# A change to a kernel

A Trainium2 kernel in Tile for eight cores. Each change is traced through the code before it is run; then its result is given, and at the end why.

## The inputs

From the reference program:

~~~python
D_MODEL = 1024
BATCH = 1
SEQ = 256
DEPTH = 2
CTX_LEN = 256
GRID_W = 64
N_Q_HEADS = 8
N_KV_HEADS = 2
HEAD_DIM = 64
ATTN_WIDTH = N_Q_HEADS * HEAD_DIM
KV_WIDTH = N_KV_HEADS * HEAD_DIM
Q_BLOCK = 128
ROPE_THETA = 10000.0
LRU_WIDTH = 512
LRU_BLOCKS = 8
LRU_BLOCK = LRU_WIDTH // LRU_BLOCKS
CONV_WIDTH = 4
LRU_C = 8.0
N_DIRS = 2
MIX_WIDTH = ATTN_WIDTH + LRU_WIDTH
IN_WIDTH = ATTN_WIDTH + 2 * KV_WIDTH + 2 * LRU_WIDTH
N_EXPERTS = 16
N_EXPERT_GROUPS = 4
EXPERTS_PER_GROUP = N_EXPERTS // N_EXPERT_GROUPS
TOP_K = 2
D_EXPERT = 512
N_MOD = 6
NORM_EPS = 1e-6
kernel_name = "hybrid_gqa_rglru_grouped_moe_dit"
_drawn_inputs = setup_float32
def setup_float32(seed: int = 0) -> dict:
    key = jax.random.key(0)
    ks = jax.random.split(key, 32)
    f32 = jnp.float32
    D = D_MODEL
    def nrm(k, shape, scale):
        return jax.random.normal(k, shape, f32) * scale
    a_pow = jax.random.uniform(ks[16], (DEPTH, N_DIRS, LRU_WIDTH), f32, minval=0.9, maxval=0.999)
    a_base = a_pow ** (1.0 / LRU_C)
    lru_lambda = jnp.log(a_base) - jnp.log1p(-a_base)
    return {
        "x": nrm(ks[0], (BATCH, SEQ, D), 1.0),
        "c": nrm(ks[1], (BATCH, D), 1.0),
        "ctx": nrm(ks[2], (BATCH, CTX_LEN, D), 1.0),
        "c_ctx": nrm(ks[3], (D,), 1.0),
        "ada_w": nrm(ks[4], (DEPTH, D, N_MOD * D), 0.5 * D ** -0.5),
        "ada_b": nrm(ks[5], (DEPTH, N_MOD * D), 0.02),
        "norm1_g": 1.0 + nrm(ks[6], (DEPTH, D), 0.02),
        "w_in": nrm(ks[7], (DEPTH, D, IN_WIDTH), D ** -0.5),
        "q_norm_g": 1.0 + nrm(ks[8], (DEPTH, HEAD_DIM), 0.02),
        "k_norm_g": 1.0 + nrm(ks[9], (DEPTH, HEAD_DIM), 0.02),
        "conv_w": nrm(ks[10], (DEPTH, CONV_WIDTH, LRU_WIDTH), CONV_WIDTH ** -0.5),
        "conv_b": nrm(ks[11], (DEPTH, LRU_WIDTH), 0.02),
        "lru_wa": nrm(ks[12], (DEPTH, N_DIRS, LRU_BLOCKS, LRU_BLOCK, LRU_BLOCK), LRU_BLOCK ** -0.5),
        "lru_ba": nrm(ks[13], (DEPTH, N_DIRS, LRU_WIDTH), 0.1),
        "lru_wx": nrm(ks[14], (DEPTH, N_DIRS, LRU_BLOCKS, LRU_BLOCK, LRU_BLOCK), LRU_BLOCK ** -0.5),
        "lru_bx": nrm(ks[15], (DEPTH, N_DIRS, LRU_WIDTH), 0.1),
        "lru_lambda": lru_lambda,
        "attn_out_g": 1.0 + nrm(ks[17], (DEPTH, ATTN_WIDTH), 0.02),
        "lru_out_g": 1.0 + nrm(ks[18], (DEPTH, LRU_WIDTH), 0.02),
        "w_out": nrm(ks[19], (DEPTH, MIX_WIDTH, D), MIX_WIDTH ** -0.5),
        "norm2_g": 1.0 + nrm(ks[20], (DEPTH, D), 0.02),
        "router_w": nrm(ks[21], (D, N_EXPERTS), D ** -0.5),
        "router_b": nrm(ks[22], (N_EXPERTS,), 0.01),
        "exp_w_gate": nrm(ks[23], (DEPTH, N_EXPERTS, D, D_EXPERT), D ** -0.5),
        "exp_w_up": nrm(ks[24], (DEPTH, N_EXPERTS, D, D_EXPERT), D ** -0.5),
        "exp_w_down": nrm(ks[25], (DEPTH, N_EXPERTS, D_EXPERT, D), D_EXPERT ** -0.5),
        "final_g": 1.0 + nrm(ks[26], (D,), 0.02),
    }
def setup_float32(seed=0):
    import zlib
    import numpy as np
    out = dict(_drawn_inputs(seed))
    spreads = {}
    factors = {'q_norm_g': 4.987,
     'k_norm_g': 3.853,
     'lru_ba': 8.0,
     'attn_out_g': 2.997,
     'lru_out_g': 4.079,
     'final_g': 2.777}
    for name, (base, spread) in spreads.items():
        noise = np.random.default_rng([zlib.crc32(name.encode()), seed]).standard_normal(out[name].shape)
        drawn = base * np.exp(spread * noise) if base else spread * noise
        out[name] = __import__('jax').numpy.asarray(drawn.astype(out[name].dtype))
    for name, factor in factors.items():
        out[name] = (out[name] * factor).astype(out[name].dtype)
    return out
def setup_inputs():
    return {k: jnp.asarray(v).astype(jnp.bfloat16) for k, v in setup_float32(0).items()}
~~~

## The kernel

This version passes the check below. Parts that the changes do not touch are left out, as marked.

~~~python
import numpy as np
from concourse import mybir
import concourse.bass as bass
BF = mybir.dt.bfloat16
F16 = mybir.dt.float16
F32 = mybir.dt.float32
U32 = mybir.dt.uint32
A = mybir.AluOpType
AF = mybir.ActivationFunctionType
X = mybir.AxisListType.X
CORES = [list(range(8))]
ALL = ("core_a", "core_b", "hbm")
EPS = 1e-6
LNEXP = "natural_log_exp_and_others"
def input_shard_spec():
    return {
        "c": (None, ALL),
        "c_ctx": (ALL,),
        "ada_w": (None, ALL, None),
        "conv_w": (None, None, ALL),
        "conv_b": (None, ALL),
        "lru_wa": (None, None, ALL, None, None),
# ... lines 23 to 44 left out
def kernel(tc, ins, outs):
    nc = tc.nc
    V, S, G, PE, SP = nc.vector, nc.scalar, nc.gpsimd, nc.tensor, nc.sync
# ... lines 48 to 60 left out
    ET = mybir.EngineType
    SYNC = mybir.DependencyInfo(mybir.DependencyClass.Sync, mybir.DependencyReason.DATA)
    def after(dma, *marks):
        for m in marks:
            tc.add_manual_dep(dma.ins, m.ins.name, SYNC, reason="pacing of a bulk load")
        return dma
# ... lines 67 to 73 left out
    ):
        def ps(shape=(128, 512), dt=F32):
            return PS.tile(list(shape), dt, name="ps", tag="ps")
        def warm(n, rows=None):
            pw = ps()
            for i in range(n):
                PE.matmul(pw[:], lhsT=idb, rhs=ada0[:, 0:512], start=True, stop=True)
        crow = C.tile([2, 128], BF, name="crow")
        cb16 = C.tile([128, 256], BF, name="cb16")
        idb = cb16[:, 0:128]
        bdt = cb16[:, 128:256]
        ada0 = W.tile([128, 2048], BF, name="ada0")
        xt = B.tile([128, 4, 1024], BF, name="xt", tag="hT")
        p1 = C.tile([128, 128], BF, name="p1")
        p2 = C.tile([42, 128], BF, name="p2")
        V.memset(p2[:], 0.0)
        SP.dma_start(out=cb16[:], in_=c_b16[:, :])
        S.dma_start(out=crow[1:2, :], in_=ins["c"][:, :])
        SP.dma_start(out=crow[0:1, :], in_=ins["c_ctx"][:].rearrange("(o n) -> o n", o=1))
        SP.dma_start(out=ada0[:], in_=ins["ada_w"][0, :, 0:2048])
        p3 = C.tile([2, 128], BF, name="p3")
        SP.dma_start(out=xt[:, 0:2], in_=ins["ctx"][0].rearrange("(t p) d -> p t d", p=128))
        SP.dma_start(out=xt[:, 2:4], in_=ins["x"][0].rearrange("(t p) d -> p t d", p=128))
        S.dma_start(out=p1[0:96, :], in_=ins["ada_b"].rearrange("l (b p) -> (l b) p", p=128))
        S.dma_start(out=p1[96:112, :], in_=ins["norm1_g"].rearrange("l (b p) -> (l b) p", p=128))
        S.dma_start(out=p1[112:128, :], in_=ins["norm2_g"].rearrange("l (b p) -> (l b) p", p=128))
        G.dma_start(out=p3[:], in_=ins["lru_lambda"].rearrange("l d p -> l (d p)"))
        def load_win(l, cols=range(5), w=None, marks=()):
            if w is None:
                w = W.tile([128, 8, 5, 64], BF, name=f"win{l}", tag="win", bufs=2)
            src = ins["w_in"][l].rearrange("(k p) c -> p k c", p=128)
            offs = [pid * 64, kv * 64 + 512, kv * 64 + 640, pid * 64 + 768, pid * 64 + 1280]
            for i in cols:
                after(SP.dma_start(out=w[:, :, i, :], in_=src[:, :, bass.ds(offs[i], 64)]), *marks)
            return w
        rows = C.tile([1, 272], BF, name="rows")
        rows3 = rows[:, 0:256].rearrange("o (l a p) -> o l a p", l=2, a=2)
        G.dma_start(out=rows3[:, :, 0], in_=ins["q_norm_g"][:, :].unsqueeze(0))
        G.dma_start(out=rows3[:, :, 1], in_=ins["k_norm_g"][:, :].unsqueeze(0))
        G.dma_start(out=rows[:, 256:272], in_=ins["router_b"].rearrange("(o n) -> o n", o=1))
        G.dma_start(out=p2[32:40, 0:64], in_=ins["conv_w"].rearrange("l j p -> (l j) p"))
        G.dma_start(out=p2[40:42, 0:64], in_=ins["conv_b"][:, :])
        cf32 = C.tile([128, 280], F32, name="cf32")
        rope = cf32[:, 0:256].rearrange("p (a b c) -> p a b c", a=2, b=2)
        iot = cf32[:, 256:272]
        grp8 = cf32[:, 272:280]
        def load_ada(l, *marks):
            n = 4096 if l == 0 else 6144
            w = W.tile([128, 6144], BF, name=f"ada{l}r", tag="adar")
            for o in range(0, n, 2048):
                after(SP.dma_start(out=w[:, o:o + 2048], in_=ins["ada_w"][l, :, 6144 - n + o:6144 - n + o + 2048]), *marks)
            return w
        def load_wout(l, *marks):
            w = W.tile([128, 8, 1024], BF, name="wout", tag="wout")
            for h in range(2):
                after(SP.dma_start(out=w[h * 64:h * 64 + 64],
                                   in_=ins["w_out"][l, h * 512:h * 512 + 512, :].rearrange("(r p) c -> p r c", p=64)), *marks)
            return w
        def load_w(key, nm, l, e, *marks, w=None, ks=slice(0, 8)):
            if w is None:
                w = W.tile([128, 8, 512], BF, name=nm + str(e), tag=nm + str(e))
            after(SP.dma_start(out=w[:, ks], in_=ins[key][l, e].rearrange("(k p) c -> p k c", p=128)[:, ks]), *marks)
            return w
        def load_up(l, e, *marks):
            return [load_w("exp_w_gate", "wg", l, e, *marks), load_w("exp_w_up", "wu", l, e, *marks)]
        def load_down(l, e, *marks):
            w = W.tile([128, 4, 1024], BF, name="wd" + str(e), tag="wd" + str(e))
            after(SP.dma_start(out=w[:], in_=ins["exp_w_down"][l, e].rearrange("(k p) c -> p k c", p=128)), *marks)
            return w
        S.preload_act_table_set("exp_and_others")
        pc = ps((128, 2), BF)
        PE.transpose(pc[:], crow[:], idb[0:2, 0:2])
        cT = C.tile([128, 2], F32, name="cT")
        V.tensor_copy(cT[:], pc[:])
        th = T.tile([128, 2], F32, name="th")
        S.activation(th[:], cT[:], AF.Tanh, scale=0.5)
        S.preload_act_table_set(LNEXP)
        sp4 = C.tile([128, 2], F32, name="sp4")
        sn4 = C.tile([128, 2], F32, name="sn4")
        V.tensor_scalar(out=th[:], in0=th[:], scalar1=0.5, scalar2=0.5, op0=A.mult, op1=A.add)
        V.tensor_mul(cT[:], cT[:], th[:])
        chl = C.tile([128, 4], F16, name="chl")
        V.tensor_copy(chl[:, 0:2], cT[:])
        V.tensor_sub(chl[:, 2:4], cT[:], chl[:, 0:2])
        epst = C.tile([128, 2], F32, name="epst")
        V.memset(epst[:, 0:1], EPS)
        V.memset(epst[:, 1:2], 1e-30)
        eps = epst[:, 0:1]
        def rsqrt(out, in_, n):
            S.activation(out, in_, AF.Ln, scale=1.0 / n, bias=epst[0:in_.shape[0], 0:1])
            S.activation(out, out, AF.Exp, scale=-0.5)
        mod = C.tile([128, 2, 6, 8, 2], F32, name="mod")
        def mod_matmuls(w, nblk):
            pm = ps((128, nblk, 4))
            for i in range(nblk):
                PE.matmul(pm[:, i, :], lhsT=w[:, i * 128:i * 128 + 128], rhs=chl[:], start=True, stop=True)
            return pm
        def mod_pack(name, pm, nblk):
            hi = T.tile([128, nblk, 2], F32, name="mhi" + name, tag="mhi")
            V.tensor_copy(hi[:], pm[:, :, 0:2])
            mp = C.tile([128, nblk * 2], F32, name="mp" + name)
            mark = V.tensor_add(mp[:].rearrange("p (b s) -> p b s", s=2), hi[:], pm[:, :, 2:4])
            return mp, mark
        def mod_gather(name, mp, nblk):
            mr = T.tile([128, 8, nblk * 2], F32, name="mr" + name, tag="mr")
            with tc.collective(replica_groups=CORES, shared_outs=[mr[:]], sems=1) as cc:
                inc = cc.remote_dma_broadcast_einops(mr[:], mp[:], remote_sem=cc.sems[0], repeat="R p f -> S p R f")
                cc.wait_inc(cc.sems[0], inc or 16, acquire=[mr[:]])
            return mr
        def mod_sum(name, mr, nblk, b0):
            ms = T.tile([128, nblk * 2], F32, name="ms" + name, tag="ms")
            V.tensor_reduce(ms[:], mr[:].rearrange("p r f -> p f r"), axis=X, op=A.add)
            dst = mod[:].rearrange("p l m b s -> p (l m b) s")[:, b0:b0 + nblk, :]
            return V.tensor_add(dst, ms[:].rearrange("p (b s) -> p b s", s=2),
                                prm[:, b0:b0 + nblk].unsqueeze(2).to_broadcast([128, nblk, 2]))
        idh = C.tile([128, 128], F16, name="idh")
        G.tensor_copy(idh[:], idb)
        onesb = C.tile([128, 128], BF, name="onesb")
        G.memset(onesb[:], 1.0)
        mpa, mark_mp = mod_pack("a", mod_matmuls(ada0, 16), 16)
        mra = mod_gather("a", mpa, 16)
        win = [load_win(0, range(5), marks=[mark_mp]), None]
        SP.dma_start(out=cf32[:], in_=c_f32[:, :])
        SP.dma_start(out=p2[0:16, 0:64], in_=ins["attn_out_g"].rearrange("l (r p) -> (l r) p", p=64))
        SP.dma_start(out=p2[0:16, 64:128], in_=ins["lru_out_g"].rearrange("l (r p) -> (l r) p", p=64))
        SP.dma_start(out=p2[16:24, :], in_=ins["final_g"].rearrange("(b p) -> b p", p=128))
        SP.dma_start(out=p2[24:26, :], in_=ins["lru_ba"].rearrange("l d p -> l (d p)"))
        SP.dma_start(out=p2[26:28, :], in_=ins["lru_bx"].rearrange("l d p -> l (d p)"))
        warm(6)
        ada_r = [load_ada(0, mark_mp), None]
        pt = ps((128, 128), BF)
        PE.transpose(pt[:], p1[:], idb[:])
        prm = C.tile([128, 128], F32, name="prm")
        pb = ps((128, 272))
        PE.matmul(pb[:], lhsT=onesb[0:1, :], rhs=rows[:, 0:272], start=True, stop=True)
        gq = C.tile([128, 272], F32, name="gq")
        plam = ps((128, 2), BF)
        PE.transpose(plam[:], p3[:], idb[0:2, 0:2])
        warm(6)
        ss4 = T.tile([128, 4], F32, name="ss4")
        def token_stats(t):
            sqx = T.tile([128, 1024], BF, name="sqx", tag="ti" if t % 2 else "tr")
            if t % 2 == 0:
                S.activation(sqx[:], xt[:, t], AF.Square, accum_out=ss4[:, t:t + 1])
            else:
                V.scalar_tensor_tensor(out=sqx[:], in0=xt[:, t], scalar=1.0, in1=xt[:, t], op0=A.mult, op1=A.mult,
                                       accum_out=ss4[:, t:t + 1])
        token_stats(0)
        token_stats(1)
        rb = C.tile([64, 16], F32, name="rb")
        token_stats(2)
        token_stats(3)
        rs4 = T.tile([128, 4], F32, name="rs4")
        rsqrt(rs4[:], ss4[:], 1024)
        V.tensor_copy(prm[:], pt[:])
        mark_e1 = mod_sum("a", mra, 16, 0)
        am0 = T.tile([128, 8, 2], F32, name="am", tag="am")
        V.scalar_tensor_tensor(out=am0[:], in0=mod[:, 0, 1], scalar=1.0,
                               in1=prm[:, 96:104].unsqueeze(2).to_broadcast([128, 8, 2]), op0=A.add, op1=A.mult)
        drs = T.tile([128, 4, 128], F16, name="drs", tag="qT")
        for t in range(2):
            V.tensor_scalar(out=drs[:, t], in0=idb, scalar1=rs4[:, t:t + 1], scalar2=None, op0=A.mult)
            S.activation(drs[:, t + 2], idb, AF.Copy, scale=rs4[:, t + 2:t + 3])
        S.copy(gq[:], pb[:])
        lr = T.tile([128, 2], F32, name="lr")
        V.tensor_scalar(out=lr[:], in0=plam[:], scalar1=-1.0, scalar2=0.0, op0=A.mult, op1=A.max)
        lt = T.tile([128, 2], F32, name="lt")
        V.tensor_scalar(out=lt[:], in0=plam[:], scalar1=-1.0, scalar2=None, op0=A.mult)
        V.tensor_tensor(out=lt[:], in0=lt[:], in1=plam[:], op=A.max)
        V.tensor_copy(p2[32:42, 64:128], p2[32:42, 0:64])
        def proj_k(l, hB, k, pqs):
            for s in (1, 0):
                for t in range(2):
                    mark = PE.matmul(pqs[s][:, t, 0:192], lhsT=hB[:, k, s, t * 128:t * 128 + 128],
                              rhs=win[l][:, k, 0:3, :].rearrange("p a b -> p (a b)"),
                              start=(k == 0 and t == 0), stop=(k == 7 and t == 1))
            return mark
        def proj_g(l, h, k, pg):
            PE.matmul(pg[:].rearrange("p s (r t) -> p s r t", t=32), lhsT=win[l][:, k, 3:5, :].rearrange("p a b -> p (a b)"),
                      rhs=h, start=(k == 0), stop=(k == 7))
        pqs0 = [ps((128, 2, 256)) for s in range(2)]
        hB0 = T.tile([128, 8, 2, 256], F16, name="hB", tag="ys")
        def normed_k(k):
            px = ps((128, 4, 128))
            for t in range(4):
                PE.matmul(px[:, t], lhsT=xt[:, t, k * 128:k * 128 + 128], rhs=drs[:, t], start=True, stop=True)
            pxs = px[:].rearrange("p (s t) c -> p s (t c)", s=2)
            for s in range(2):
                if k % 2 == 0:
                    S.activation(hB0[:, k, s], pxs[:, s], AF.Identity, scale=am0[:, k, s:s + 1], bias=mod[:, 0, 0, k, s:s + 1])
                else:
                    V.tensor_scalar(out=hB0[:, k, s], in0=pxs[:, s], scalar1=am0[:, k, s:s + 1],
                                    scalar2=mod[:, 0, 0, k, s:s + 1], op0=A.mult, op1=A.add)
        normed_k(0)
        normed_k(1)
        prm2 = C.tile([128, 42], F32, name="prm2")
        hb = C.tile([128, 4], F32, name="hb")
        dg = []
        def conv_taps(l, E, *marks):
            d = C.tile([128, 5, 128], F16, name=f"dg{l}")
            G.memset(d[:], 0.0)
            j = 32 + l * 4
            after(E.tensor_mul(d[0:64, 0:4, :], idb[0:64].unsqueeze(1).to_broadcast([64, 4, 128]),
                               prm2[0:64, j:j + 4].unsqueeze(2).to_broadcast([64, 4, 128])), *marks)
            after(E.tensor_mul(d[64:128, 1:5, :], idb[64:128].unsqueeze(1).to_broadcast([64, 4, 128]),
                               prm2[64:128, j + 3:j - 1:-1].unsqueeze(2).to_broadcast([64, 4, 128])), *marks)
            dg.append(d)
        CG, SG = [], []
        def layer_tables(l, E):
            cg = C.tile([128, 2, 2, 64], F32, name=f"cg{l}")
            sg = C.tile([128, 2, 2, 64], F32, name=f"sg{l}")
            for qk in range(2):
                o = l * 128 + qk * 64
                g = gq[:, o:o + 64]
                E.tensor_mul(cg[:, :, qk, :], rope[:, 0], g.unsqueeze(1).to_broadcast([128, 2, 64]))
                g4 = g.rearrange("p (a b c) -> p a b c", a=2, b=2)
                s4v = rope[:, 1].rearrange("p t (a b c) -> p t a b c", a=2, b=2)
                o4 = sg[:, :, qk, :].rearrange("p t (a b c) -> p t a b c", a=2, b=2)
                for t in range(2):
                    for b in range(2):
                        E.tensor_mul(o4[:, t, :, b], s4v[:, t, :, b], g4[:, :, 1 - b])
            CG.append(cg)
            SG.append(sg)
        layer_tables(0, G)
        normed_k(2)
        normed_k(3)
        for k in range(8):
            if k < 4:
                normed_k(k + 4)
            proj_k(0, hB0, k, pqs0)
            if k == 2:
                ptp2 = ps((128, 42), BF)
                PE.transpose(ptp2[:], p2[:], idb[0:42, 0:42])
        V.tensor_copy(prm2[:], ptp2[:])
        S.activation(lt[:], lt[:], AF.Exp, scale=-1.0)
        S.activation(lt[:], lt[:], AF.Ln, bias=1.0)
        conv_taps(0, G)
        V.tensor_scalar(out=hb[:], in0=prm2[:, 24:28], scalar1=0.5, scalar2=None, op0=A.mult)
        V.tensor_add(lr[:], lr[:], lt[:])
        V.tensor_scalar(out=sp4[:], in0=lr[:], scalar1=4.0, scalar2=None, op0=A.mult)
        V.tensor_scalar(out=sn4[:], in0=lr[:], scalar1=-4.0, scalar2=None, op0=A.mult)
        wax = C.tile([128, 2, 2, 128], BF, name="wax")
        G.memset(wax[:], 0.0)
        for d in range(2):
            for i, nm in enumerate(("lru_wa", "lru_wx")):
                SP.dma_start(out=wax[d * 64:d * 64 + 64, :, i, d * 64:d * 64 + 64],
                             in_=ins[nm][:, d, 0].rearrange("l p c -> p l c"))
        wout = [load_wout(0, mark_e1), None]
        xo = C.tile([64, 1024], BF, name="xo")
        SP.dma_start(out=xo[0:32, :], in_=ins["ctx"][0, bass.ds(pid * 32, 32), :])
        SP.dma_start(out=xo[32:64, :], in_=ins["x"][0, bass.ds(pid * 32, 32), :])
        rwb = C.tile([128, 8, 16], BF, name="rwb")
        SP.dma_start(out=rwb[:], in_=ins["router_w"].rearrange("(k p) e -> p k e", p=128))
        cf16 = C.tile([128, 544], F16, name="cf16")
        SP.dma_start(out=cf16[:], in_=c_f16[:, :])
        slots, tri, slotr = cf16[:, 0:256], cf16[:, 256:384], cf16[:, 384:544]
        onesh = C.tile([128, 1], F16, name="onesh")
        G.memset(onesh[:], 1.0)
        ones4 = C.tile([128, 4], F16, name="ones4")
        G.memset(ones4[:], 1.0)
        seg = C.tile([128, 8], F16, name="seg")
        G.memset(seg[:], 1.0)
        G.memset(seg[:, 4:5], 0.0)
        wgu = [[load_up(0, 0, mark_e1), [load_w("exp_w_gate", "wg", 0, 1, mark_e1, ks=slice(0, 4))]], [None, None]]
        wdn = [[None, None], [None, None]]
        outg = C.tile([128, 2, 8], BF, name="outg")
        rw = C.tile([128, 8, 16], F32, name="rw")
        xT = C.tile([128, 8, 64], F32, name="xT")
        def late_setup(mark_q):
            G.tensor_copy(outg[:], prm2[:, 0:16].rearrange("p (l r) -> p l r", l=2))
            after(G.tensor_copy(rw[:], rwb[:]), mark_q)
            V.tensor_scalar(out=rb[:], in0=iot[0:64, :], scalar1=-2.4e-7, scalar2=0.5, op0=A.mult, op1=A.add)
            V.tensor_add(rb[:], rb[:], gq[0:64, 256:272])
            px = ps((128, 8, 64), BF)
            for b in range(8):
                PE.transpose(px[:, b, :], xo[:, b * 128:(b + 1) * 128], idb[0:64, 0:64])
            S.copy(xT[:], px[:])
        def bc_mod(v, s0):
            ns = 2 - s0
            return v[:, :, s0:2].unsqueeze(3).to_broadcast([128, v.shape[1], ns, 32])
        def xview(t, s0):
            return t[:, :, s0 * 32:64].rearrange("p b (s t) -> p b s t", t=32)
        class Stats:
            def __init__(self, s0):
                self.s0, self.n = s0, 0
                self.sq = T.tile([128, 8, 64 - 32 * s0], BF, name="nsq", tag="nsq")
                self.pn = ps((128, 64 - 32 * s0))
            def add(self, b0, b1):
                S.activation(self.sq[:, b0:b1], xT[:, b0:b1, self.s0 * 32:64], AF.Square)
                for b in range(b0, b1):
                    PE.matmul(self.pn[:], lhsT=onesb[:], rhs=self.sq[:, b, :], start=(b == 0), stop=(b == 7))
        def norm_rs(st, s0):
            rs = T.tile([128, 64 - 32 * s0], F32, name="nrs", tag="nrs")
            rsqrt(rs[:], st.pn[:], 1024)
            return rs
        def modulated(l, mi, goff, s0, st, out16, outf=None):
            nt = 64 - 32 * s0
            ns = 2 - s0
            am = T.tile([128, 8, 2], F32, name="am", tag="am")
            V.scalar_tensor_tensor(out=am[:], in0=mod[:, l, mi + 1], scalar=1.0,
                                   in1=prm[:, goff + l * 8:goff + l * 8 + 8].unsqueeze(2).to_broadcast([128, 8, 2]),
                                   op0=A.add, op1=A.mult)
            hx = T.tile([128, 8, nt], F32, name="hx", tag="hx")
            bc = lambda t, b, w: t.unsqueeze(1).to_broadcast([128, 4, w])
            sl = [slice(0, 4), slice(4, 8)]
            vw = lambda t: t.rearrange("p b (s t) -> p b s t", t=32)
# ... lines 380 to 393 left out
        def allgather(name, mine, free, dt, part=128):
            ev = B.tile([part, 8, free], dt, name=name, tag=name)
            with tc.collective(replica_groups=CORES, shared_outs=[ev[:]], sems=1) as cc:
                inc = cc.remote_dma_broadcast_einops(ev[:], mine, remote_sem=cc.sems[0], repeat="R p f -> S p R f")
                cc.wait_inc(cc.sems[0], inc or 16, acquire=[ev[:]])
            return ev
        def allgather2(name, mine, nt):
            whole = B.tile([128, 2, 8, 4 * nt], F16, name=name, tag="hT")
            evs = [whole[:, hf] for hf in range(2)]
            with tc.collective(replica_groups=CORES, shared_outs=evs, sems=2) as cc:
                incs = [cc.remote_dma_broadcast_einops(evs[hf], mine[hf][:].rearrange("p b t -> p (b t)"),
                                                       remote_sem=cc.sems[hf], repeat="R p f -> S p R f") for hf in range(2)]
                for hf in range(2):
                    cc.wait_inc(cc.sems[hf], incs[hf] or 16, acquire=[evs[hf]])
            return evs
        def alltoall(name, mine, free, dt):
            ev = B.tile([128, 8, free], dt, name=name, tag=name)
            with tc.collective(replica_groups=CORES, shared_outs=[ev[:]], sems=1) as cc:
                inc = cc.remote_dma_broadcast_einops(ev[:], mine, remote_sem=cc.sems[0], rearrange="R p S f -> S p R f")
                cc.wait_inc(cc.sems[0], inc or 16, acquire=[ev[:]])
            return ev
        mrs = []
        def mixer(l, hB, pqs, pg):
# ... lines 417 to 422 left out
            up = T.tile([128, 2, 260], F16, name="up", tag="up")
            G.memset(up[:, :, 0:2], 0.0)
            G.memset(up[:, :, 258:260], 0.0)
            qT = T.tile([65, 2, 512], F16, name="qT", tag="qT")
            G.memset(qT[64:65, 1, :], 8.0)
            va = T.tile([128, 4, 65], F16, name="va", tag="va")
            G.memset(va[:, :, 64:65], 1.0)
            q4s, sss, qns = [None, None], [None, None], [None, None]
            for s in (1, 0):
                q4s[s] = pqs[s][:, :, 0:128].rearrange("p t (a c) -> p t a c", a=2)
                sq = T.tile([128, 2, 2, 64], F32, name="qsq", tag="qsq", bufs=2)
                mark_q = S.activation(sq[:], q4s[s], AF.Square)
                sss[s] = T.tile([128, 2, 2], F32, name="qss", tag="qss", bufs=2)
                V.tensor_reduce(sss[s][:], sq[:], axis=X, op=A.add)
            rsqrt(sss[1][:], sss[1][:], 64)
            rsqrt(sss[0][:], sss[0][:], 64)
            if last:
                wgu[1][1] = load_up(1, 1, mark_q)
                wdn[1][0] = load_down(1, 0, mark_q)
            S.preload_act_table_set("exp_and_others")
            for s in range(2):
                V.tensor_copy(up[0:64, s, 2:258], pg[0:64, s])
                V.tensor_copy(up[64:128, s, 2:258], up[0:64, s, 257:1:-1])
            u0 = 256 * s0
            gh = T.tile([128, 512], F32, name="gh", tag="gh")
            ghv = gh[64:128, u0:512]
            if not last:
                S.activation(ghv, pg[64:128].rearrange("p s t -> p (s t)")[:, u0:512], AF.Copy, scale=0.5)
            for s in (1, 0):
                qns[s] = T.tile([128, 2, 2, 64], F32, name="qn", tag="qn", bufs=2)
                V.tensor_mul(qns[s][:], q4s[s], sss[s][:].unsqueeze(3).to_broadcast([128, 2, 2, 64]))
            qol = T.tile([128, 2, 2, 64], F16, name="qo", tag="qo", bufs=2)
            m1 = T.tile([128, 2, 2, 64], F32, name="m1", tag="m1")
            m2 = T.tile([128, 2, 2, 64], F32, name="m2", tag="m2")
            G.tensor_mul(m1[:], qns[1][:], CG[l][:])
            v5 = lambda t: t[:].rearrange("p t a (h b c) -> p (t a h) b c", h=2, b=2)
            for b in range(2):
                V.tensor_mul(v5(m2)[:, :, b], v5(qns[1])[:, :, 1 - b], v5(SG[l])[:, :, b])
            qoc = T.tile([128, 2, 2, 64], F16, name="qo", tag="qo", bufs=2)
            mark_qo = G.tensor_mul(qoc[:], qns[0][:], gq[:, l * 128:l * 128 + 128].rearrange("p (a c) -> p a c", a=2)
                         .unsqueeze(1).to_broadcast([128, 2, 2, 64]))
            V.tensor_add(qol[:], m1[:], m2[:])
            qos = [qoc, qol]
            def qk_transposes(s):
                pt_ = ps((64, 2, 2, 128), F16)
                for a in range(2):
                    for t in range(2):
                        PE.transpose(pt_[:, a, t, :], qos[s][:, t, a, :], idh[:])
                V.tensor_copy(qT[0:64, :, s * 256:s * 256 + 256], pt_[:].rearrange("p a t c -> p a (t c)"))
            ucv = T.tile([128, 2, 256], F16, name="ucv", tag="ucv")
            t32 = lambda nm: T.tile([128, 2, 256], F32, name=nm, tag=nm)
            tr, aa, tl, ti, a2, g1, g2 = [t32(n) for n in ("tr", "aa", "tl", "ti", "a2", "g1", "g2")]
            pcs, pgs = [], []
            for s in range(2):
                pcv = ps((128, 256))
                for i in range(5):
                    PE.matmul(pcv[:], lhsT=dg[l][:, i, :], rhs=up[:, s, i:i + 256], start=(i == 0), stop=(i == 4))
                S.activation(ucv[:, s], pcv[:], AF.Identity, bias=prm2[:, 40 + l:41 + l])
            if last:
                V.tensor_scalar(out=ghv, in0=pg[64:128].rearrange("p s t -> p (s t)")[:, u0:512], scalar1=0.5, scalar2=None, op0=A.mult)
            for s in (1, 0):
                V.tensor_copy(va[:, s * 2:s * 2 + 2, 0:64], pqs[s][:, :, 128:192])
            for s in range(2):
                pgs.append(ps((128, 2, 256)))
                for i in range(2):
                    PE.matmul(pgs[s][:, i], lhsT=wax[:, l, i, :], rhs=ucv[:, s], start=True, stop=True)
            qk_transposes(1)
            qk_transposes(0)
            g1v = g1[:].rearrange("p s t -> p (s t)")[64:128, u0:512]
            g2v = g2[:].rearrange("p s t -> p (s t)")[64:128, u0:512]
            after(G.tensor_mul(g1v, ghv, ghv), mark_qo)
            V.scalar_tensor_tensor(out=g2v, in0=g1v, scalar=0.25 / 0.044715, in1=ghv, op0=A.add, op1=A.mult)
            for s in range(2):
                S.activation(tr[:, s], pgs[s][:, 0], AF.Tanh, scale=0.5, bias=hb[:, l:l + 1])
            S.activation(aa[:], tr[:], AF.Exp, scale=sn4[:, l:l + 1], bias=sn4[:, l:l + 1])
            S.activation(tl[:], tr[:], AF.Tanh, scale=sp4[:, l:l + 1], bias=sp4[:, l:l + 1])
            for s in range(2):
                G.tensor_mul(a2[:, s], aa[:, s], aa[:, s])
            for s in range(2):
                S.activation(ti[:, s], pgs[s][:, 1], AF.Tanh, scale=0.5, bias=hb[:, 2 + l:3 + l])
            S.activation(g2v, g2v, AF.Tanh, scale=8 * 0.044715 * 0.7978845608028654)
            S.preload_act_table_set(LNEXP)
            mx = T.tile([128, 4], F32, name="mx", tag="mx")
            nmx = T.tile([128, 4], F16, name="nmx", tag="nmx")
            pm = ps((1, 4, 128))
            for s in range(1, s0 - 1, -1):
                for b in (2 * s, 2 * s + 1):
                    nk = 256 if b < 2 else 512
                    pS = ps((128, nk))
                    PE.matmul(pS[:], lhsT=qT[0:64, 0, b * 128:b * 128 + 128], rhs=qT[0:64, 1, 0:nk], start=True, stop=True)
                    V.tensor_reduce(mx[:, b:b + 1], pS[:], axis=X, op=A.max)
                V.tensor_scalar(out=nmx[:, 2 * s:2 * s + 2], in0=mx[:, 2 * s:2 * s + 2], scalar1=-0.125, scalar2=None, op0=A.mult)
                for b in (2 * s, 2 * s + 1):
                    PE.matmul(pm[:, b, :], lhsT=nmx[:, b:b + 1], rhs=idh[:], start=True, stop=True)
                if s == 1:
                    for t in range(2):
                        V.scalar_tensor_tensor(out=a2[:, t], in0=a2[:, t], scalar=1.0, in1=tl[:, t], op0=A.add, op1=A.mult)
                if s == 0:
                    V.scalar_tensor_tensor(out=ti[:, 0], in0=ti[:, 0], scalar=1.0, in1=ucv[:, 0], op0=A.add, op1=A.mult)
                V.tensor_copy(qT[64:65, 0, s * 256:s * 256 + 256], pm[:, 2 * s:2 * s + 2].rearrange("o b t -> o (b t)"))
                if s == s0:
                    for t in range(1 - s0, 2):
                        V.scalar_tensor_tensor(out=ti[:, t], in0=ti[:, t], scalar=1.0, in1=ucv[:, t], op0=A.add, op1=A.mult)
            def root(s):
                S.activation(a2[:, s], a2[:, s], AF.Ln, scale=0.25, bias=epst[:, 1:2])
                S.activation(a2[:, s], a2[:, s], AF.Exp, scale=0.5)
            pT = T.tile([128, 6, 256], F16, name="pT", tag="pT")
            def probs(s):
                for kk in range(2 + 2 * s):
                    if kk % 2 == 0:
                        pS = ps((128, 2, 256))
                    h = kk % 2
                    PE.matmul(pS[:, h, :], lhsT=qT[:, 1, kk * 128:kk * 128 + 128], rhs=qT[:, 0, s * 256:s * 256 + 256],
                              start=True, stop=True)
                    if h == 1:
                        k0 = 2 * s + kk - 1
                        S.activation(pT[:, k0:k0 + 2, :], pS[:], AF.Exp, scale=0.125)
            root(0)
            root(1)
            for s in range(1, s0 - 1, -1):
                probs(s)
            G.tensor_mul(g2v, g2v, ghv)
            G.tensor_add(g2v, g2v, ghv)
            mix = T.tile([128, 8, nq], F16, name="mix", tag="mix")
            mv = mix[:].rearrange("p r (s t) -> p s r t", t=32)
            hs = T.tile([128, 2, 256], F32, name="hs", tag="hs")
            hh = T.tile([128, 2, 256], F32, name="hh", tag="g1")
            def recur(s):
                V.tensor_mul(ti[:, s], ti[:, s], a2[:, s])
                V.tensor_tensor_scan(out=hh[:, s], data0=aa[:, s], data1=ti[:, s],
                                     initial=hh[:, 0, 255:256] if s else 0.0, op0=A.mult, op1=A.add)
            def rec_sum(s):
                V.tensor_add(hs[64:128, s], hh[0:64, s], hh[64:128, s, ::-1])
            def rec_out(s):
                (V if s else G).tensor_mul(mv[64:128, s - s0], g2[64:128, s].rearrange("p (r t) -> p r t", t=32),
                                           hs[64:128, s].rearrange("p (r t) -> p r t", t=32))
            recur(0)
            nb = 4 - 2 * s0
            pO = ps((128, nb, 65))
            for b in range(3, 2 * s0 - 1, -1):
                s, t = b // 2, b % 2
                n = 2 + 2 * s
                for kk in range(n):
                    PE.matmul(pO[:, b - 2 * s0, :], lhsT=pT[:, 2 * s + kk, t * 128:t * 128 + 128], rhs=va[:, kk, :],
                              start=(kk == 0), stop=(kk == n - 1))
            if l == 0:
                pmb = mod_matmuls(ada_r[0], 32)
            recur(1)
            zr = T.tile([128, nb], F32, name="zr", tag="zr")
            V.reciprocal(zr[:], pO[:, :, 64])
            on = T.tile([128, nb, 64], F16, name="on", tag="on")
            V.tensor_mul(on[:], pO[:, :, 0:64], zr[:].unsqueeze(2).to_broadcast([128, nb, 64]))
            for s in range(s0, 2):
                rec_sum(s)
            for s in range(s0, 2):
                rec_out(s)
            if l == 0:
                mrs.extend(mod_pack("b", pmb, 32))
# ... lines 581 to 588 left out
        for l in range(2):
# ... lines 590 to 597 left out
            else:
                h16 = [T.tile([128, 4, 64], F16, name="h16", tag="h16%d" % hf) for hf in range(2)]
                modulated(l, 0, 96, 0, st, h16)
                hA = allgather2("hA", h16, 64)
                hB = T.tile([128, 8, 2, 256], F16, name="hB", tag="ys")
# ... lines 603 to 625 left out
            mn = T.tile([128, 8, nq], F32, name="mn", tag="hx")
            V.tensor_mul(mn[:], mr[:], outg[:, l].unsqueeze(2).to_broadcast([128, 8, nq]))
            sq = T.tile([128, 8, nq], BF, name="mixsq", tag="nsq")
            mark = S.activation(sq[:], mr[:], AF.Square)
# ... lines 630 to 639 left out
            rs = T.tile([128, nq], F32, name="mrs", tag="nrs")
            rsqrt(rs[:], pn[:], 512)
            mh = T.tile([128, 8, nq], F16, name="mh", tag="mh")
            for hf in range(2):
                V.tensor_mul(mh[:, hf * 4:hf * 4 + 4], mn[:, hf * 4:hf * 4 + 4], rs[:].unsqueeze(1).to_broadcast([128, 4, nq]))
            if l == 0:
                mod_sum("b", mrb, 32, 16)
# ... lines 647 to 657 left out
            for hf in range(2):
                bs = slice(hf * 4, hf * 4 + 4)
                po = pos[hf]
                tt = T.tile([128, 4, nq], F32, name="tt", tag="tt", bufs=2)
# ... lines 662 to 665 left out
            h2f = T.tile([128, 8, nq], F32, name="h2f", tag="h2f")
            h2h = [T.tile([128, 4, nq], F16, name="h2h", tag="h16%d" % hf) for hf in range(2)]
# ... lines 668 to 670 left out
            J = nq // 16
            pr = ps((nq, 16))
            pht = [ps((nq, 4, 128), F16) for hf in range(2)]
            ht = T.tile([nq, 1024], F16, name="ht", tag="tl")
# ... lines 675 to 680 left out
            th_ = T.tile([nq, 16], F32, name="th_", tag="th_")
            S.activation(th_[:], pr[:], AF.Tanh, scale=0.5)
            if l == 0:
                pmc = mod_matmuls(ada_r[1], 48)
            warm(3 if l == 0 else 6)
            bi = T.tile([nq, 4, 4], F32, name="bi", tag="bi")
            bif = bi[:].rearrange("p g e -> p (g e)")
            V.scalar_tensor_tensor(out=bif, in0=th_[:], scalar=0.5, in1=rb[0:nq, :], op0=A.mult, op1=A.add)
            sc = T.tile([nq, 16], F32, name="sc", tag="sc")
            V.tensor_scalar(out=sc[:], in0=th_[:], scalar1=0.5, scalar2=0.5, op0=A.mult, op1=A.add)
            pair = T.tile([nq, 4, 6], F32, name="pair", tag="pair")
# ... lines 692 to 694 left out
            gs = T.tile([nq, 4], F32, name="gs", tag="gs")
            V.tensor_reduce(gs[:], pair[:], axis=X, op=A.max)
            m8 = T.tile([nq, 8], F32, name="m8", tag="m8")
            gm = T.tile([nq, 1], F32, name="gm", tag="gm")
            V.tensor_reduce(gm[:], gs[:], axis=X, op=A.max)
            pen = T.tile([nq, 4], F32, name="pen", tag="pen")
            V.tensor_scalar(out=pen[:], in0=gs[:], scalar1=gm[:], scalar2=-1e30, op0=A.is_lt, op1=A.mult)
            pay = T.tile([nq, 8, 3], F16, name="pay", tag="pay")
            V.tensor_scalar(out=pay[:, :, 0].rearrange("p (g r) -> p g r", r=2), in0=gs[:].unsqueeze(2).to_broadcast([nq, 4, 2]),
                            scalar1=gm[:], scalar2=None, op0=A.is_ge)
            V.tensor_add(bi[:], bi[:], pen[:].unsqueeze(2).to_broadcast([nq, 4, 4]))
            V.max(m8[:], bif)
            oh = T.tile([nq, 16], F32, name="oh", tag="oh")
            wsum = T.tile([nq, 1], F32, name="wsum", tag="wsum")
# ... lines 709 to 712 left out
            hTw = B.tile([128, 2, J, 512], F16, name="hT", tag="hT")
            rc = B.tile([128, J, 3], F16, name="rc", tag="rc")
            with tc.collective(replica_groups=CORES, shared_outs=[hTw[:, 0], hTw[:, 1], rc[:]], sems=3) as cc:
                def send_half(hf):
                    return cc.remote_dma_broadcast_einops(hTw[:, hf], ht[:, hf * 512:hf * 512 + 512], remote_sem=cc.sems[hf],
                                                          repeat="R (j p) f -> S (R p) j f", sizes={"j": J, "p": 16})
# ... lines 719 to 726 left out
            def group_scan():
                inc_ = T.tile([128, J], F16, name="inc_", tag="inc_")
                V.tensor_tensor_scan(out=inc_[:], data0=ones4[:, 0:J], data1=rc[:, :, 0], initial=0.0, op0=A.mult, op1=A.add)
                return inc_
            def group_ranks(inc_):
                prk = ps((128, 2))
                PE.matmul(prk[:, 0:1], lhsT=tri, rhs=inc_[:, J - 1:J], start=True, stop=True)
                PE.matmul(prk[0:1, 1:2], lhsT=onesh[:], rhs=inc_[:, J - 1:J], start=True, stop=True)
                return prk
            def group_places(inc_, prk):
                sl = T.tile([128, J], F32, name="sl", tag="sl")
                V.scalar_tensor_tensor(out=sl[:], in0=inc_[:], scalar=prk[:, 0:1], in1=rc[:, :, 0], op0=A.add, op1=A.mult)
                return sl, prk[0:1, 1:2]
            def pair_slots():
                sel = T.tile([128, 2, J], F16, name="sel", tag="sel")
                V.tensor_scalar(out=sel[:], in0=rc[:, :, 1:3].rearrange("p j e -> p e j"), scalar1=0.0, scalar2=None, op0=A.is_gt)
                inc_ = T.tile([128, 2, J], F16, name="inc2", tag="inc2")
# ... lines 744 to 748 left out
                slp = T.tile([128, 2, J], F32, name="slp", tag="slp")
# ... lines 750 to 753 left out
            cnt = T.tile([1, 2], mybir.dt.int32, name="cnt", tag="cnt")
            cf = T.tile([1, 4], F32, name="cf", tag="cf")
            state = {}
            def counts_a():
                V.tensor_copy(cf[:, 0:2], n2)
                V.scalar_tensor_tensor(out=cf[:, 2:3], in0=cf[:, 0:1], scalar=-96.0, in1=cf[:, 1:2], op0=A.add, op1=A.add)
                V.scalar_tensor_tensor(out=cf[:, 2:3], in0=cf[:, 0:1], scalar=cf[:, 2:3], in1=cf[:, 1:2], op0=A.max, op1=A.max)
                state["inc"] = group_scan()
            def counts_b():
                V.tensor_copy(cnt[:, 0:1], cf[:, 2:3])
                V.tensor_scalar(out=cf[:, 2:3], in0=cf[:, 2:3], scalar1=160.0, scalar2=None, op0=A.is_gt)
                state["prk"] = group_ranks(state["inc"])
            def counts_c():
                state["sl"], ng = group_places(state["inc"], state["prk"])
                V.tensor_mul(cf[:, 3:4], ng, cf[:, 2:3])
                V.tensor_copy(cnt[:, 1:2], cf[:, 3:4])
# ... lines 770 to 775 left out
            NT = 8 * nq
            C0 = 256 if l == 0 else 128
            yss = [T.tile([128, 8, 4, nq], F16, name="ys", tag=("ys", "ysp")[i]) for i in range(2)]
            def moe(c0, n, first, pair=False):
# ... lines 780 to 782 left out
                P = T.tile([128, J, n], F16, name="P", tag="aa")
                if pair:
                    E1 = T.tile([128, J, w], F16, name="E1", tag="ti")
# ... lines 786 to 790 left out
                else:
                    s_ = state["sl"]
                    if c0:
                        s_ = T.tile([128, J], F32, name="sl2", tag="sl2")
# ... lines 795 to 799 left out
                hg = T.tile([128, 8, n], F16, name="hg", tag="hg")
                if pair:
                    nrc = T.tile([128, J], F16, name="nrc", tag="nrc")
# ... lines 803 to 812 left out
                cb = T.tile([128, 2, w], F16, name="cb", tag="cb")
                hid = T.tile([128, 8, n], F16, name="hid", tag="hid")
# ... lines 815 to 817 left out
                PT = T.tile([128, nb, J, 128], F16, name="PT", tag="tr")
                for e in range(2):
                    for m in range(4):
# ... lines 821 to 825 left out
                        if e == 0 and m == 0:
                            pcb = ps((128, 2, w))
                            for e2 in range(2):
                                more = pair and e2 == 0
                                for j in range(J):
                                    PE.matmul(pcb[:, e2], lhsT=rc[:, j, 1 + e2:2 + e2].to_broadcast([128, 128]),
                                              rhs=E1[:, j, :] if pair and e2 else P[:, j, 0:w], start=(j == 0),
                                              stop=(j == J - 1 and not more))
                                if more:
                                    for j in range(J):
                                        PE.matmul(pcb[:, 0, n - w:w], lhsT=nrc[:, j:j + 1].to_broadcast([128, 128]),
                                                  rhs=E1[:, j, 0:2 * w - n], start=False, stop=(j == J - 1))
                            S.activation(cb[:], pcb[:], AF.Copy, scale=0.5)
                        ft = T.tile([128, w], F32, name="ft", tag="ft", bufs=2)
                        S.activation(ft[:], pp[:, 0], AF.Tanh, scale=0.5)
                        V.scalar_tensor_tensor(out=ft[:], in0=ft[:], scalar=1.0, in1=pp[:, 0], op0=A.add, op1=A.mult)
                        fu = T.tile([128, w], F16, name="fu", tag="fu", bufs=2)
# ... lines 843 to 858 left out
                ysl = T.tile([128, nb, 1024], F16, name="ysl", tag="ysl")
# ... lines 860 to 872 left out
                for b in range(8):
# ... lines 874 to 877 left out
                    for s in range(s0, 2):
# ... lines 879 to 881 left out
                        if not first:
                            tz = T.tile([128, 256], F16, name="tz", tag="tz")
# ... lines 884 to 887 left out
                        elif b % 2:
                            S.activation(o, z, AF.Copy, scale=gate)
                        else:
                            V.tensor_scalar(out=o, in0=z, scalar1=gate, scalar2=None, op0=A.mult)
            mark_P = None
            if l == 0:
                mk = [V.tensor_copy(T.tile([1, 1], F32, name="mk", tag="mk")[:], slp[0:1, 0, 0:1])]
# ... lines 895 to 914 left out
            yrs = [B.tile([128, 8, 4 * nq], F16, name="yr%d" % i, tag="yr%d" % i) for i in range(2)]
# ... lines 916 to 934 left out
        fx = T.tile([128, 8, 32], F32, name="fx", tag="hx")
        V.tensor_mul(fx[:], xT[:, :, 32:64], prm2[:, 16:24].unsqueeze(2).to_broadcast([128, 8, 32]))
        fb = T.tile([128, 8, 32], BF, name="fb", tag="h16")
        V.tensor_mul(fb[:], fx[:], rs[:].unsqueeze(1).to_broadcast([128, 8, 32]))
        ob = T.tile([32, 1024], BF, name="ob")
        pf = ps((32, 8, 128), BF)
# ... lines 941 to 945 left out
        oAs = [W.tile([32, 8, 512], BF, name="oA", tag="wout" if hf else "adar") for hf in range(2)]
# ... lines 947 to 955 left out
~~~

## The check

Each version is built for the chip and then run in the instruction-level simulator with its race detector on. The run must end, and the outputs must be finite and agree with the reference within bounds. A version can fail by a data race, a semaphore race, a deadlock, NaN or inf, wrong values, a read of memory that it has not written, or a refusal by the build. The simulator fills memory that was never written with NaN and refuses most reads of bytes that still belong to an earlier tile. Tile gives a tile its slot at its first write; tiles of one tag take their slots in the order in which the code first writes them, while other ready work may be reordered; a deadlock over slots is found when the kernel is built.

## Change 1, to the kernel above

~~~diff
--- before.py
+++ after.py
@@ -268,6 +268,7 @@
         normed_k(1)
         prm2 = C.tile([128, 42], F32, name="prm2")
         hb = C.tile([128, 4], F32, name="hb")
+        hcb = C.tile([128, 2], F32, name="hcb")
         dg = []
         def conv_taps(l, E, *marks):
             d = C.tile([128, 5, 128], F16, name=f"dg{l}")
@@ -309,6 +310,7 @@
         S.activation(lt[:], lt[:], AF.Ln, bias=1.0)
         conv_taps(0, G)
         V.tensor_scalar(out=hb[:], in0=prm2[:, 24:28], scalar1=0.5, scalar2=None, op0=A.mult)
+        V.tensor_scalar(out=hcb[:], in0=prm2[:, 40:42], scalar1=0.5, scalar2=None, op0=A.mult)
         V.tensor_add(lr[:], lr[:], lt[:])
         V.tensor_scalar(out=sp4[:], in0=lr[:], scalar1=4.0, scalar2=None, op0=A.mult)
         V.tensor_scalar(out=sn4[:], in0=lr[:], scalar1=-4.0, scalar2=None, op0=A.mult)
@@ -477,7 +479,7 @@
                 pcv = ps((128, 256))
                 for i in range(5):
                     PE.matmul(pcv[:], lhsT=dg[l][:, i, :], rhs=up[:, s, i:i + 256], start=(i == 0), stop=(i == 4))
-                S.activation(ucv[:, s], pcv[:], AF.Identity, bias=prm2[:, 40 + l:41 + l])
+                S.activation(ucv[:, s], pcv[:], AF.Identity, scale=0.5, bias=hcb[:, l:l + 1])
             if last:
                 V.tensor_scalar(out=ghv, in0=pg[64:128].rearrange("p s t -> p (s t)")[:, u0:512], scalar1=0.5, scalar2=None, op0=A.mult)
             for s in (1, 0):
@@ -493,13 +495,13 @@
             after(G.tensor_mul(g1v, ghv, ghv), mark_qo)
             V.scalar_tensor_tensor(out=g2v, in0=g1v, scalar=0.25 / 0.044715, in1=ghv, op0=A.add, op1=A.mult)
             for s in range(2):
-                S.activation(tr[:, s], pgs[s][:, 0], AF.Tanh, scale=0.5, bias=hb[:, l:l + 1])
+                S.activation(tr[:, s], pgs[s][:, 0], AF.Tanh, bias=hb[:, l:l + 1])
             S.activation(aa[:], tr[:], AF.Exp, scale=sn4[:, l:l + 1], bias=sn4[:, l:l + 1])
             S.activation(tl[:], tr[:], AF.Tanh, scale=sp4[:, l:l + 1], bias=sp4[:, l:l + 1])
             for s in range(2):
                 G.tensor_mul(a2[:, s], aa[:, s], aa[:, s])
             for s in range(2):
-                S.activation(ti[:, s], pgs[s][:, 1], AF.Tanh, scale=0.5, bias=hb[:, 2 + l:3 + l])
+                S.activation(ti[:, s], pgs[s][:, 1], AF.Tanh, bias=hb[:, 2 + l:3 + l])
             S.activation(g2v, g2v, AF.Tanh, scale=8 * 0.044715 * 0.7978845608028654)
             S.preload_act_table_set(LNEXP)
             mx = T.tile([128, 4], F32, name="mx", tag="mx")
@@ -524,8 +526,7 @@
                     for t in range(1 - s0, 2):
                         V.scalar_tensor_tensor(out=ti[:, t], in0=ti[:, t], scalar=1.0, in1=ucv[:, t], op0=A.add, op1=A.mult)
             def root(s):
-                S.activation(a2[:, s], a2[:, s], AF.Ln, scale=0.25, bias=epst[:, 1:2])
-                S.activation(a2[:, s], a2[:, s], AF.Exp, scale=0.5)
+                G.tensor_scalar(out=a2[:, s], in0=a2[:, s], scalar1=0.0, scalar2=0.5, op0=A.max, op1=A.pow)
             pT = T.tile([128, 6, 256], F16, name="pT", tag="pT")
             def probs(s):
                 for kk in range(2 + 2 * s):
~~~

### Trace

1. Hunks in order.
 - `hcb`: a new [128, 2] F32 tile in pool `C`, 8 bytes of data per partition.
 - A V `tensor_scalar` fills `hcb` from `prm2[:, 40:42]` times 0.5.
 - The convolution evacuation into `ucv` gains `scale=0.5` and takes its bias from `hcb[:, l:l + 1]`.
 - The `tr` and `ti` Tanh activations lose `scale=0.5`; their biases stay in `hb`.
 - `root(s)` drops two S activations on `a2[:, s]` (Ln, Exp) for one G `tensor_scalar` with max then pow. No semaphore, PSUM tile or tag changes.

2. Who writes `hcb` before its first read? `V.tensor_copy(prm2[:], ptp2[:])` precedes the new line, which writes both columns on all 128 partitions. Columns 40 and 41 are rows 40 and 41 of `p2`: `G.dma_start(out=p2[40:42, 0:64], in_=ins["conv_b"][:, :])` gives the lower half and `V.tensor_copy(p2[32:42, 64:128], p2[32:42, 0:64])` the upper. For l = 0 the read is column 0, for l = 1 column 1, as 40 + l was. The mixer reads it only as an activation bias. Tile tracks the V-to-S dependency, so the write is complete.

3. Is the new evacuation exactly half the old one? ACTIVATE computes func(scale * in + bias), per the Trainium skill's ScalarE page. Old: p + b. New: 0.5p + 0.5b. `pcv` stays in one PSUM bank (256 F32 = 1024 bytes) and only the constants change. Halving is exact in F32, and in F16 except near the subnormal range, where the lost amounts are far below the check's scale.

4. Do the gates see the same argument? `PE.matmul(pgs[s][:, i], lhsT=wax[:, l, i, :], rhs=ucv[:, s], ...)` is linear, so `pgs` now holds half the pre-activation. Old: tanh(0.5·z + hb). New: tanh(z/2 + hb), with `hb` already 0.5 times columns 24:28. Both i = 0 (`tr`) and i = 1 (`ti`) lost the scale, so neither is halved twice. The `aa` and `tl` lines read the unchanged `tr`.

5. Where else is `ucv` read? `ti = (ti + 1) * ucv` appears once for s = 0 inside the `s == 0` branch, and again in the `s == s0` loop over `range(1 - s0, 2)`. With s0 = 0 that loop runs t = 1 only, and with s0 = 1 it runs t = 0, 1; each half is multiplied once. Old value: 2·sigmoid·u. New value: sigmoid·u. So `ti` is halved, and a factor of 2 must return elsewhere.

6. Does `root` return it? Old: exp(0.5·ln(0.25·a2 + 1e-30)) = 0.5·sqrt(a2). New: max(a2, 0)^0.5 = sqrt(a2). In `recur`, `V.tensor_mul(ti[:, s], ti[:, s], a2[:, s])` gave 2·sigmoid·u·0.5·sqrt(a2), and now gives sigmoid·u·sqrt(a2): equal. The scan's other input, `aa`, is untouched.

7. Can pow give NaN? `a2` = (a² + 1)·tl, with `tl` the Tanh of a nonnegative product, since `sp4` is 4 times a softplus and tr + 1 lies in [0, 2]. A small negative from table error is clamped by `op0=A.max`, scalar 0.0; 0^0.5 is 0, finite.

8. Is the G instruction legal? `a2` comes from `t32`, an F32 SBUF tile, so the ban on GpSimd touching PSUM is not met. The form has one input and two immediate scalars, in place on identical elements. The Trainium skill does not say whether pow runs on GpSimd; that remains a modest uncertainty.

9. Order and cycles on G: earlier G work wrote `a2 = aa * aa`, V rewrote it with `tl`, then G roots it, then V's `recur` reads it. `root(0)` waits for V's t = 0 instruction, which waits on S and earlier G results; nothing there waits for a later G instruction. After it G does `G.tensor_mul(g2v, g2v, ghv)`, which needs S's Tanh, issued earlier. No cycle. G-to-V and V-to-G are tracked tile dependencies, hence semaphores.

10. What depended on the removed activations? `S.preload_act_table_set(LNEXP)` still serves the Exp in `probs` and later `rsqrt` calls. `epst[:, 1:2]` loses its printed reader and only stays written. Removing S work cannot starve a wait, since `recur` now takes `a2` from G.

11. Weighing: the scale bookkeeping balances on every path, and `hcb` is written before use. The riskiest new access is the in-place G pow on `a2`; V's `recur` multiplication is ordered after it by Tile's dependency tracking, and `op0=A.max` keeps its argument nonnegative. The residual risk is a refusal of pow on that engine. The forecast is a pass.

Verdict before the run: it passes the check (chance of passing: 87 in 100).

### Result

The version was refused by the build.

~~~text
AssertionError: tensor_scalar on nc.gpsimd: op0=max and op1=pow must each be one of bypass, add, subtract, mult, max, min, is_equal, is_gt, is_ge, is_le, is_lt, the Pool engine's TENSOR_SCALAR op set (neuron-cc: NCC_IXCG966 "Instruction engine check failed (Pool)"; a bit-vector op pair is a Vector-engine-only form there, NCC_IBIR766). not_equal and the bit-vector ops run on nc.vector.tensor_scalar; divide, pow, mod and abs_max on neither engine's tensor_scalar
~~~

## Why change 1 failed

Another version passed the same check. Against the failing version:

~~~diff
--- before.py
+++ after.py
@@ -157,7 +157,7 @@
         V.tensor_sub(chl[:, 2:4], cT[:], chl[:, 0:2])
         epst = C.tile([128, 2], F32, name="epst")
         V.memset(epst[:, 0:1], EPS)
-        V.memset(epst[:, 1:2], 1e-30)
+        V.memset(epst[:, 1:2], 0.5)
         eps = epst[:, 0:1]
         def rsqrt(out, in_, n):
             S.activation(out, in_, AF.Ln, scale=1.0 / n, bias=epst[0:in_.shape[0], 0:1])
@@ -526,7 +526,7 @@
                     for t in range(1 - s0, 2):
                         V.scalar_tensor_tensor(out=ti[:, t], in0=ti[:, t], scalar=1.0, in1=ucv[:, t], op0=A.add, op1=A.mult)
             def root(s):
-                G.tensor_scalar(out=a2[:, s], in0=a2[:, s], scalar1=0.0, scalar2=0.5, op0=A.max, op1=A.pow)
+                G.tensor_tensor(out=a2[:, s], in0=a2[:, s], in1=epst[:, 1:2].to_broadcast([128, 256]), op=A.pow)
             pT = T.tile([128, 6, 256], F16, name="pT", tag="pT")
             def probs(s):
                 for kk in range(2 + 2 * s):
~~~

The cause is one added line, `G.tensor_scalar(out=a2[:, s], in0=a2[:, s], scalar1=0.0, scalar2=0.5, op0=A.max, op1=A.pow)`. The message gives the deciding rule: both ops of a `tensor_scalar` on `nc.gpsimd` must come from the Pool engine's TENSOR_SCALAR set of eleven names, bypass through is_lt. `max` is in the set and `pow` is not, so the assertion fires when the builder reaches the first `root(0)`. The message adds that pow is allowed on neither engine's `tensor_scalar`, so a move to `nc.vector` would be refused as well.

The repair is the second hunk, which writes the root as `G.tensor_tensor(..., in1=epst[:, 1:2].to_broadcast([128, 256]), op=A.pow)`, another instruction form, which this build accepts. The exponent now has to be a tensor, so the first hunk makes `epst[:, 1:2]` hold 0.5. Its old 1e-30 had its only printed reader in the removed Ln line.

That cures the refusal and computes the same square root; the version passed the check. It drops the clamp at 0.0, and the 1e-30 floor of the original Ln line had already gone with change 1, so it relies on `a2` being nonnegative, as (a² + 1) times a Tanh of nonnegative arguments should be.

On a chip. The build refuses this version, so no program exists and nothing reaches a chip.

The trace in hindsight. Step 8 went wrong. It checked the memory space and the operand count, then wrote "The Trainium skill does not say whether pow runs on GpSimd; that remains a modest uncertainty" and let that count towards a pass. The question was the right one, and step 11 named the very refusal that came. Two signs were printed: pow occurs in no printed line of the kernel before the change, and the only ops its printed `tensor_scalar` lines use are mult, add, max, is_lt, is_ge and is_gt, all of them on V. Those signs raise the suspicion; the rule itself stands in the message.

Steps 3 to 6 hold on recount: `ucv` halved, `pgs` halved, `ti` halved, and the root doubled from 0.5·sqrt(a2) to sqrt(a2). The passing version keeps all of that. Step 7's clamp of a small negative holds for a form that was never built; the passing version has no clamp.

To carry over. When a change puts an ALU op that the kernel has not used before into `tensor_scalar`, check both op0 and op1 against that instruction's op set on that engine. By the message, pow is refused in `tensor_scalar` on gpsimd and vector alike; in this case the `tensor_tensor` form on gpsimd was accepted.
